# A change to a kernel

A Trainium2 kernel in Tile. Each change is traced through the code before it is run; then its result is given, and at the end why.

## The inputs

From the reference program:

~~~python
D_MODEL = 1024
BATCH = 1
SEQ = 512
DEPTH = 2
GRID_W = 64
CTX_LEN = 256
D_MIX = D_MODEL
CONV_W = D_MIX // 4
CONV_GROUPS = 4
CONV_K = 31
GLA_W = D_MIX // 4
GLA_HEADS = 4
GLA_DV = GLA_W // GLA_HEADS
GLA_DK = GLA_DV // 2
GLA_RANK = 16
GLA_GATE_NORM = 16.0
GLA_CHUNK = 64
ATT_W = D_MIX - CONV_W - GLA_W
HEAD_DIM = 64
N_HEADS = ATT_W // HEAD_DIM
N_KV_HEADS = 2
Q_BLOCK = 128
ROPE_BASE = 10000.0
ROT_FREQS = HEAD_DIM // 4
D_FF = 2816
N_MOD = 9
EPS = 1e-6
IN_SIZES = (CONV_W, CONV_W, GLA_HEADS * GLA_DK, GLA_HEADS * GLA_DK, GLA_W, GLA_W,
            GLA_RANK, GLA_RANK, ATT_W, N_KV_HEADS * HEAD_DIM, N_KV_HEADS * HEAD_DIM)
IN_WIDTH = sum(IN_SIZES)
kernel_name = "hymba_style_conv_gla_gqa_macaron_dit"
_drawn_inputs = setup_inputs
def setup_inputs(seed: int = 0) -> dict:
    key = jax.random.key(seed)
    ks = jax.random.split(key, 20)
    nrm = lambda k, shape, s: jax.random.normal(k, shape, jnp.float32) * s
    D = D_MODEL
    return {
        "x": nrm(ks[0], (BATCH, SEQ, D), 1.0),
        "c": nrm(ks[1], (BATCH, D), 1.0),
        "ctx": nrm(ks[2], (BATCH, CTX_LEN, D), 1.0),
        "c_ctx": nrm(ks[3], (D,), 1.0),
        "w_ada": nrm(ks[4], (DEPTH, D, N_MOD * D), 0.5 * D ** -0.5),
        "b_ada": nrm(ks[5], (DEPTH, N_MOD * D), 0.02),
        "g_norm": 1.0 + nrm(ks[6], (DEPTH, 3, D), 0.02),
        "w_ffn_in": nrm(ks[7], (DEPTH, 2, D, 2 * D_FF), D ** -0.5),
        "w_ffn_out": nrm(ks[8], (DEPTH, 2, D_FF, D), D_FF ** -0.5),
        "w_in": nrm(ks[9], (DEPTH, D, IN_WIDTH), D ** -0.5),
        "w_out": nrm(ks[10], (DEPTH, D_MIX, D), D_MIX ** -0.5),
        "w_dw": nrm(ks[11], (DEPTH, CONV_K, CONV_W), CONV_K ** -0.5),
        "b_dw": nrm(ks[12], (DEPTH, CONV_W), 0.02),
        "conv_norm_g": 1.0 + nrm(ks[13], (DEPTH, CONV_W), 0.02),
        "conv_norm_b": nrm(ks[14], (DEPTH, CONV_W), 0.02),
        "w_gla_gate": nrm(ks[15], (DEPTH, 2, GLA_RANK, GLA_HEADS * GLA_DK), GLA_RANK ** -0.5),
        "b_gla_gate": nrm(ks[16], (DEPTH, 2, GLA_HEADS * GLA_DK), 0.1),
        "gla_norm_g": 1.0 + nrm(ks[17], (DEPTH, GLA_HEADS, GLA_DV), 0.02),
        "q_norm_g": 1.0 + nrm(ks[18], (DEPTH, HEAD_DIM), 0.02),
        "k_norm_g": 1.0 + nrm(ks[19], (DEPTH, HEAD_DIM), 0.02),
    }
def setup_inputs(seed=0):
    import zlib
    import numpy as np
    out = dict(_drawn_inputs(seed))
    spreads = {}
    factors = {'ctx': 2.811,
     'g_norm': 6.318,
     'b_dw': 43.465,
     'conv_norm_g': 64.0,
     'conv_norm_b': 64.0,
     'b_gla_gate': 8.0,
     'gla_norm_g': 8.0,
     'q_norm_g': 8.0,
     'k_norm_g': 8.0}
    for name, (base, spread) in spreads.items():
        noise = np.random.default_rng([zlib.crc32(name.encode()), seed]).standard_normal(out[name].shape)
        drawn = base * np.exp(spread * noise) if base else spread * noise
        out[name] = __import__('jax').numpy.asarray(drawn.astype(out[name].dtype))
    for name, factor in factors.items():
        out[name] = (out[name] * factor).astype(out[name].dtype)
    return out
~~~

## The kernel

This version passes the check below. Parts that the changes do not touch are left out, as marked.

~~~python
import itertools
from contextlib import ExitStack
import concourse.bass as bass
import concourse.tile as tile
from concourse import mybir
from concourse._compat import with_exitstack
F32 = mybir.dt.float32
F32R = mybir.dt.float32r
I32 = mybir.dt.int32
AF = mybir.ActivationFunctionType
ALU = mybir.AluOpType
AX = mybir.AxisListType
PSUM = bass.MemoryType.PSUM
P = 128
D = 1024
KT = D // P
NX = 512
NCT = 256
T = NX + NCT
DEPTH = 2
FT = 22
N_MOD = 9
CONV_K = 31
EPS = 1e-6
TOKW = 416
O_BADA = 0
O_GN = 72
O_WDW = O_GN + 24
O_BDW = O_WDW + 62
O_CNG = O_BDW + 2
O_CNB = O_CNG + 2
O_GLG = O_CNB + 2
O_QN = O_GLG + 2
O_KN = O_QN + 1
O_WG = O_KN + 1
CSTW = O_WG + 256
G_ID = 0
G_CEN = 128
G_UF = 256
G_UB = 384
G_SF = 512
G_SB = 640
G_COS = 768
G_SIN = 1280
G_HM = 1792
G_SEL = 1796
G_ONE = 1798
GLBW = 1800
SEGX = (0, NX)
SEGC = (NX, NCT)
SLOTS = {"A": 8, "B": 6, "C": 4, "D": 2, "E": 5, "F": 3, "G": 4, "v": 1, "q": 2, "m": 2}
@with_exitstack
def backbone_kernel(ctx: ExitStack, tc: tile.TileContext, xT_d, cT_d, wada_d, w1_d, w2_d, wt_d, wk_d, wo_d,
                    cst_d, glb_d, out_d):
    nc = tc.nc
    const = ctx.enter_context(tc.tile_pool(name="const", bufs=1))
    wp = ctx.enter_context(tc.tile_pool(name="wp", bufs=1))
    hp = ctx.enter_context(tc.tile_pool(name="hp", bufs=8))
    sp = ctx.enter_context(tc.tile_pool(name="sp", bufs=1))
    sm = ctx.enter_context(tc.tile_pool(name="sm", bufs=4))
    big = ctx.enter_context(tc.tile_pool(name="big", bufs=2, space=PSUM))
    sml = ctx.enter_context(tc.tile_pool(name="sml", bufs=2, space=PSUM))
    park = ctx.enter_context(tc.tile_pool(name="park", bufs=1, space=bass.MemoryType.DRAM))
    glb = const.tile([P, GLBW], F32, name="glb")
    cst = [const.tile([P, CSTW], F32, name=f"cst{l}") for l in range(DEPTH)]
    mods = [const.tile([P, 2, N_MOD * KT], F32, name=f"mods{l}") for l in range(DEPTH)]
    gs = [const.tile([P, 2, 3 * KT], F32, name=f"gs{l}") for l in range(DEPTH)]
    spad = const.tile([P, KT, 32], F32, name="spad")
    cT = const.tile([P, KT, 2], F32, name="cT")
    ident = glb[:, G_ID:G_ID + P]
    ones = glb[:, G_ONE:G_ONE + 1]
    sel2 = glb[:, G_SEL:G_SEL + 2]
    uf = [glb[:, G_UF:G_UF + P], glb[:, G_UB:G_UB + P]]
    us = [glb[:, G_SF:G_SF + P], glb[:, G_SB:G_SB + P]]
    cen = glb[:, G_CEN:G_CEN + P]
    cos = glb[:, G_COS:G_COS + NX]
    sin = glb[:, G_SIN:G_SIN + NX]
    hm = glb[:, G_HM:G_HM + 4]
    def slot(tag, name, shape=(P, T), dt=F32):
        return sp.tile(list(shape), dt, tag=tag, name=name, bufs=SLOTS[tag])
    def bigt(name):
        return big.tile([P, 1024], F32, tag="big", name=name)
    def smlt(name, shape=(P, 512), tag="sml"):
        return sml.tile(list(shape), F32, tag=tag, name=name, bufs=2 if tag == "sml" else 1)
    def load_split(src, n=1024):
        r = wp.tile([P, 1024], F32, tag="raw", name="raw", bufs=2)
        nc.sync.dma_start(out=r[:, :n], in_=src)
        hi = wp.tile([P, 1024], F32R, tag="whi", name="whi", bufs=3)
        lo = wp.tile([P, 1024], F32R, tag="wlo", name="wlo", bufs=3)
        nc.scalar.copy(out=hi[:, :n], in_=r[:, :n])
        nc.vector.tensor_tensor(out=lo[:, :n], in0=r[:, :n], in1=hi[:, :n].bitcast(F32), op=ALU.subtract)
        return hi, lo
    def split(hi, lo, src):
        nc.scalar.copy(out=hi, in_=src)
        nc.vector.tensor_tensor(out=lo, in0=src, in1=hi.bitcast(F32), op=ALU.subtract)
    def rsqrt(v, n):
        y = sm.tile([P, 12], F32, tag="rsq_y", name="rsq_y")[:, :n]
        nv = sm.tile([P, 12], F32, tag="rsq_n", name="rsq_n")[:, :n]
        a = sm.tile([P, 12], F32, tag="rsq_a", name="rsq_a")[:, :n]
        nc.vector.tensor_scalar(out=y.bitcast(I32), in0=v.bitcast(I32), scalar1=1, scalar2=None,
                                op0=ALU.logical_shift_right)
        nc.vector.tensor_scalar(out=nv, in0=v, scalar1=-0.5, scalar2=None, op0=ALU.mult)
        nc.vector.tensor_scalar(out=y.bitcast(I32), in0=y.bitcast(I32), scalar1=-1.0,
                                scalar2=float(0x5F3759DF), op0=ALU.mult, op1=ALU.add)
        for _ in range(4):
            nc.vector.tensor_tensor(out=a, in0=y, in1=y, op=ALU.mult)
            nc.vector.tensor_tensor(out=a, in0=a, in1=nv, op=ALU.mult)
            nc.vector.scalar_tensor_tensor(out=y, in0=a, scalar=1.5, in1=y, op0=ALU.add, op1=ALU.mult)
        return y
    def ada(l, m0):
        ms = [m for m in (m0, m0 + 1) if m < N_MOD]
        nj = 2 * len(ms)
        ps = smlt("adaps", tag="ao")
        for k in range(KT):
            for j in range(nj):
                r = slot("G", "adaw", (P, 512))
                nc.sync.dma_start(out=r, in_=wada_d[l, ms[j // 2], k, :, (j % 2) * 512:(j % 2 + 1) * 512])
                nc.tensor.matmul(out=ps[32 * j:32 * j + 32, :], lhsT=spad[:, k, :], rhs=r, start=(k == 0),
                                 stop=(k == KT - 1))
            yield
        sb = slot("F", "adasb", (P, 512))
        nc.scalar.copy(out=sb[:32 * nj], in_=ps[:32 * nj])
        pt = smlt("adapt", (P, 4, P))
        for s in range(4):
            nc.tensor.transpose(out=pt[:, s, :32 * nj], in_=sb[:32 * nj, s * P:(s + 1) * P],
                                identity=ident[:32 * nj, :32 * nj])
        for v in range(2):
            dst = mods[l][:, v, m0 * KT:m0 * KT + 4 * nj]
            nc.vector.tensor_tensor(
                out=dst.rearrange("p (j s) -> p j s", s=4),
                in0=pt[:, :, v:32 * nj:32].rearrange("p s j -> p j s"),
                in1=cst[l][:, O_BADA + m0 * KT:O_BADA + m0 * KT + 4 * nj].rearrange("p (j s) -> p j s", s=4),
                op=ALU.add)
        for m in ms:
            for v in range(2):
                d = mods[l][:, v, m * KT:(m + 1) * KT]
                if m % 3 == 1:
                    nc.vector.scalar_tensor_tensor(
                        out=gs[l][:, v, (m // 3) * KT:(m // 3 + 1) * KT], in0=d, scalar=1.0,
                        in1=cst[l][:, O_GN + (m // 3) * KT:O_GN + (m // 3 + 1) * KT],
                        op0=ALU.add, op1=ALU.mult)
                elif m in (2, 8):
                    nc.vector.tensor_scalar(out=d, in0=d, scalar1=0.5, scalar2=None, op0=ALU.mult)
        yield
    def chain(*gens):
        for g in gens:
            yield from g
    def advance(gen, n=1):
        for _ in range(n):
            if next(gen, StopIteration) is StopIteration:
                return
    xt = [None] * KT
    class Norm:
        def __init__(self, l, j):
            self.l, self.j = l, j
            self.acc = slot("v", "acc")
            self.hh = self.hl = None
        def feed(self, seg, k):
            t0, n = seg
            if k == 0:
                nc.scalar.activation(out=self.acc[:, t0:t0 + n], in_=xt[k][:, t0:t0 + n], func=AF.Square)
                return
            s = slot("F", "sq")
            nc.scalar.activation(out=s[:, :n], in_=xt[k][:, t0:t0 + n], func=AF.Square)
            if k < KT - 1:
                nc.vector.tensor_tensor(out=self.acc[:, t0:t0 + n], in0=self.acc[:, t0:t0 + n], in1=s[:, :n],
                                        op=ALU.add)
            else:
                self.finish(seg, s)
        def finish(self, seg, s):
            l, j = self.l, self.j
            t0, n = seg
            v = 0 if t0 < NX else 1
            nt = n // P
            if self.hh is None:
                self.hh = [hp.tile([P, T], F32R, tag="hh", name=f"hh{k}") for k in range(KT)]
                self.hl = [hp.tile([P, T], F32R, tag="hl", name=f"hl{k}") for k in range(KT)]
            st = smlt("st")
            for t in range(nt):
                nc.tensor.matmul(out=st[:, t:t + 1], lhsT=self.acc[:, t0 + t * P:t0 + (t + 1) * P], rhs=ones,
                                 start=True, stop=False)
                nc.tensor.matmul(out=st[:, t:t + 1], lhsT=s[:, t * P:(t + 1) * P], rhs=ones,
                                 start=False, stop=True)
            var = sm.tile([P, 4], F32, tag="var", name="var")
            nc.vector.tensor_scalar(out=var[:, :nt], in0=st[:, :nt], scalar1=1.0 / D, scalar2=EPS,
                                    op0=ALU.mult, op1=ALU.add)
            r = rsqrt(var[:, :nt], nt)
            rb = smlt("rb")
            for t in range(nt):
                nc.tensor.transpose(out=rb[:, t * P:(t + 1) * P], in_=r[:, t:t + 1].to_broadcast([P, P]),
                                    identity=ident)
            for k in range(KT):
                a = slot("E", "nrm")
                nc.vector.tensor_tensor(out=a[:, :n], in0=xt[k][:, t0:t0 + n], in1=rb[:, :n], op=ALU.mult)
                nc.scalar.activation(out=a[:, :n], in_=a[:, :n], func=AF.Identity,
                                     scale=gs[l][:, v, j * KT + k:j * KT + k + 1],
                                     bias=mods[l][:, v, 3 * j * KT + k:3 * j * KT + k + 1])
                split(self.hh[k][:, t0:t0 + n], self.hl[k][:, t0:t0 + n], a[:, :n])
    def mm3(outs, w, m, segs, first, last):
        for o, (t0, n) in zip(outs, segs):
            nc.tensor.matmul(out=o, lhsT=w[0], rhs=m[0][:, t0:t0 + n], start=first, stop=False)
        for o, (t0, n) in zip(outs, segs):
            nc.tensor.matmul(out=o, lhsT=w[0], rhs=m[1][:, t0:t0 + n], start=False, stop=False)
        for o, (t0, n) in zip(outs, segs):
            nc.tensor.matmul(out=o, lhsT=w[1], rhs=m[0][:, t0:t0 + n], start=False, stop=last)
    def add_gated(l, mod, d, seg, o):
        t0, n = seg
        v = 0 if t0 < NX else 1
        x = xt[d][:, t0:t0 + n]
        nc.vector.scalar_tensor_tensor(out=x, in0=o[:, :n], scalar=mods[l][:, v, mod * KT + d:mod * KT + d + 1],
                                       in1=x, op0=ALU.mult, op1=ALU.add)
    def ffn(l, i, nm, segs, fill, per_up, first_up, after, ends):
        j = 2 * i
        hh, hl = nm.hh, nm.hl
        nt = sum(n for _, n in segs)
        def up(f):
            ps = []
            for t in (f, FT + f):
                whi, wlo = load_split(w1_d[l, i, t])
                p = bigt("up")
                ps.append(p)
                for k in range(KT):
                    ks = slice(k * P, (k + 1) * P)
                    mm3([p[:, t0:t0 + n] for t0, n in segs], (whi[:, ks], wlo[:, ks]), (hh[k], hl[k]), segs,
                        k == 0, k == KT - 1)
            a = slot("E", "sil")
            nc.scalar.activation(out=a[:, :nt], in_=ps[0][:, :nt], func=AF.Silu)
            nc.vector.tensor_tensor(out=a[:, :nt], in0=a[:, :nt], in1=ps[1][:, :nt], op=ALU.mult)
            gh = slot("B", "gh", dt=F32R)
            gl = slot("C", "gl", dt=F32R)
            split(gh[:, :nt], gl[:, :nt], a[:, :nt])
            return gh, gl
        def down_seg(w, g, d, seg):
            t0, n = seg
            o = smlt("dn", tag=("sml" if t0 == 0 else "pj"))
            ds = slice(d * P, (d + 1) * P)
            for q in range(len(w)):
                mm3([o[:, :n]], (w[q][0][:, ds], w[q][1][:, ds]), g[q], [seg], q == 0, q == len(w) - 1)
            add_gated(l, 3 * j + 2, d, seg, o)
        def down(c, g, tail):
            w = [load_split(w2_d[l, i, 2 * c + q]) for q in range(2)]
            if not tail:
                for d in range(KT):
                    for seg in segs:
                        down_seg(w, g, d, seg)
            else:
                for seg in ends:
                    for d in range(KT):
                        down_seg(w, g, d, seg)
                        after(seg, d)
        prev = None
        for c in range(FT // 2):
            g = []
            for q in range(2):
                g.append(up(2 * c + q))
                advance(fill, first_up if c == 0 else per_up)
            if prev is not None:
                down(c - 1, prev, False)
            prev = g
        down(FT // 2 - 1, prev, True)
    PJ = ("pj", "ao")
    SWAP = [(i + 16) % 32 for i in range(32)]
    def col(l, o):
        return cst[l][:, o:o + 1]
    def mix(l, nm, last, new_norm, ends):
        hh, hl = nm.hh, nm.hl
        own = [SEGX] if last else [SEGX, SEGC]
        both = [SEGX, SEGC]
        no = sum(n for _, n in own)
        nto = no // P
        def proj(m, segs, evac, step=KT, tags=PJ):
            whi, wlo = load_split(wt_d[l, m])
            for seg in segs:
                p = smlt("pj", tag=tags[next(flip) % len(tags)])
                for k in range(KT):
                    ks = slice(k * P, (k + 1) * P)
                    mm3([p[:, :seg[1]]], (whi[:, ks], wlo[:, ks]), (hh[k], hl[k]), [seg], k == 0, k == KT - 1)
                    if (k + 1) % step == 0 and k < KT - 1:
                        yield
                evac(p[:, :seg[1]], slice(seg[0], seg[0] + seg[1]))
                yield
        flip = itertools.count()
        def run(gen):
            for _ in gen:
                pass
        def stats(src, nt, st):
            st = st[:, :16].rearrange("p (t h) -> p t h", h=2)
            for t in range(nt):
                nc.tensor.matmul(out=st[:, t, :], lhsT=src[:, t * P:(t + 1) * P], rhs=sel2, start=True, stop=True)
            return st
        def inv_rms(st, nt):
            var = sm.tile([P, 12], F32, tag="var12", name="var12")
            nc.vector.tensor_scalar(out=var[:, :2 * nt], in0=st[:, :nt, :].rearrange("p t h -> p (t h)"),
                                    scalar1=1.0 / 64, scalar2=EPS, op0=ALU.mult, op1=ALU.add)
            return rsqrt(var[:, :2 * nt], 2 * nt)
        def spread(r, nt):
            rb = bigt("spread")
            w = slot("F", "rexp", (P, 12, 64))
            nc.scalar.copy(out=w[:, :2 * nt, :], in_=r.unsqueeze(2).to_broadcast([P, 2 * nt, 64]))
            wv = w.rearrange("p a b -> p (a b)")
            for t in range(nt):
                nc.tensor.transpose(out=rb[:, t * P:(t + 1) * P], in_=wv[:, t * P:(t + 1) * P], identity=ident)
            return rb
        pk = park.tile([P, KT, T], F32, name=f"park{l}", tag=f"park{l}")
# ... lines 305 to 308 left out
        gT = slot("C", "gT", (64, T))
        nc.gpsimd.memset(gT[32:64, :], 1.0)
        tb = [bigt("tok") for _ in range(2)]
        tp = [tb[t // 2][:, 512 * (t % 2):512 * (t % 2) + TOKW] for t in range(4)]
# ... lines 313 to 323 left out
        for t in range(6):
# ... lines 325 to 327 left out
            gk = sm.tile([P, 32], F32, tag="gk", name="gk")
# ... lines 329 to 332 left out
        def vtok(t):
            return vt[t // 3][:, t % 3, :]
# ... lines 335 to 343 left out
        def conv_in(c):
            sg = slot("E", "sg")
            cv.append(slot("E", "cacc"))
            def ev_gate(p, s, sg=sg):
                nc.scalar.activation(out=sg[:, s], in_=p, func=AF.Sigmoid)
            def ev_val(p, s, sg=sg, c=c):
                dst = hx[c][:, 15:15 + NX] if s.start == 0 else hc[:, c, 15:15 + NCT]
                nc.vector.tensor_tensor(out=dst, in0=sg[:, s], in1=p, op=ALU.mult)
            run(proj(2 + 2 + c, own, ev_gate))
            run(proj(2 + c, own, ev_val))
        conv_in(0)
        kT = slot("C", "kT")
        run(proj(1, both, lambda p, s: nc.scalar.copy(out=kT[:, s], in_=p)))
        qT = slot("C", "qT")
        run(proj(0, own, lambda p, s: nc.scalar.activation(out=qT[:, s], in_=p, func=AF.Copy, scale=32 ** -0.5)))
        conv_in(1)
        hi_pri = tc.high_priority(offset=1000)
        hi_pri.__enter__()
        la = [slot("B", f"la{i}", (P, 3, 256)) for i in range(2)]
# ... lines 363 to 373 left out
        def lat(t, d):
            return la[t // 3][:, t % 3, d * P:(d + 1) * P]
        kend = [slot("B", f"kend{i}", (P, 3, 2, P)) for i in range(2)]
        for i in range(2):
# ... lines 378 to 390 left out
        for d in range(2):
# ... lines 392 to 396 left out
            dc = sm.tile([P, 12], F32, tag=f"dec{d}", name=f"dec{d}", bufs=1)
# ... lines 398 to 430 left out
        oT = [slot("D", f"oT{a}") for a in range(2)]
# ... lines 432 to 461 left out
        hi_pri.__exit__(None, None, None)
        def rope(x, sh):
            nc.vector.stream_shuffle(out=sh[:, :NX], in_=x[:, :NX], mask=SWAP)
            nc.gpsimd.tensor_tensor(out=sh[:, :NX], in0=sh[:, :NX], in1=sin, op=ALU.mult)
            nc.gpsimd.tensor_tensor(out=x[:, :NX], in0=x[:, :NX], in1=cos, op=ALU.mult)
            nc.vector.tensor_tensor(out=x[:, :NX], in0=x[:, :NX], in1=sh[:, :NX], op=ALU.add)
        def pjt(name):
            return smlt(name, tag=PJ[next(flip) % 2])
        kx = slot("G", "kx")
        tmp = slot("G", "ktmp")
        def ev_k(p, s):
            nc.scalar.activation(out=kx[:, s], in_=p, func=AF.Copy, scale=col(l, O_KN))
            nc.scalar.activation(out=tmp[:, s], in_=p, func=AF.Square)
        run(proj(8, both, ev_k))
        r = inv_rms(stats(tmp, 6, pjt("kst")), 6)
        w = slot("G", "kexp", (P, 12, 64))
        nc.scalar.copy(out=w, in_=r.unsqueeze(2).to_broadcast([P, 12, 64]))
        wv = w.rearrange("p a b -> p (a b)")
        for t0, n in both:
            rb = pjt("krb")
            for t in range(n // P):
                nc.tensor.transpose(out=rb[:, t * P:(t + 1) * P], in_=wv[:, t0 + t * P:t0 + (t + 1) * P],
                                    identity=ident)
            nc.vector.tensor_tensor(out=kx[:, t0:t0 + n], in0=kx[:, t0:t0 + n], in1=rb[:, :n], op=ALU.mult)
        rope(kx, tmp)
        kh = slot("G", "kh", dt=F32R)
        kl = slot("G", "kl", dt=F32R)
        split(kh, kl, kx)
        K2 = []
        for e in range(2):
            pr = []
            for s in (kh, kl):
                t_ = slot("C", "kdup", dt=F32R)
                for g in range(2):
                    nc.gpsimd.dma_start(out=t_[64 * g:64 * g + 64, :], in_=s[64 * e:64 * e + 64, :])
                pr.append(t_)
            K2.append(pr)
        Q2, NRQ = {}, {}
        def queries(m):
            x = slot("G", "qx")
            tmp = slot("G", "qtmp")
            def ev_q(p, s):
                nc.scalar.activation(out=x[:, s], in_=p, func=AF.Copy, scale=col(l, O_QN))
                nc.scalar.activation(out=tmp[:, s], in_=p, func=AF.Square)
            run(proj(9 + m, own, ev_q))
            y = inv_rms(stats(tmp, nto, pjt("qst")), nto)
            r = sm.tile([P, 12], F32, tag=f"rq{m}", name=f"rq{m}", bufs=1)
            nc.vector.tensor_scalar(out=r[:, :2 * nto], in0=y, scalar1=-0.125, scalar2=None, op0=ALU.mult)
            NRQ[m] = r
            rope(x, tmp)
            qh = slot("G", "qh", dt=F32R)
            ql = slot("G", "ql", dt=F32R)
            split(qh[:, :no], ql[:, :no], x[:, :no])
            pr = []
            for e in range(2):
                t_ = slot("B", "qst2", dt=F32R)
                nc.gpsimd.dma_start(out=t_[0:64, :no], in_=qh[64 * e:64 * e + 64, :no])
                nc.gpsimd.dma_start(out=t_[64:128, :no], in_=ql[64 * e:64 * e + 64, :no])
                pr.append(t_)
            Q2[m] = pr
# ... lines 522 to 536 left out
        for a in range(2):
            s_ = slot("E", "sr")
            run(proj(6 + a, own, lambda p, s, s_=s_: nc.scalar.activation(out=s_[:, s], in_=p, func=AF.Silu)))
            sr.append(s_)
        mh = [hp.tile([P, T], F32R, tag="hh", name=f"mh{k}") for k in range(KT)]
        ml = [hp.tile([P, T], F32R, tag="hl", name=f"ml{k}") for k in range(KT)]
        for c in range(2):
            acc = cv[c]
            cp = bigt("cp")
            for t0, n in own:
# ... lines 547 to 564 left out
        pes, pts, sums, aos = {}, {}, {}, {}
        def keys(t):
            ks = both if t < 4 else [SEGC]
            return ks, ks[0][0], sum(n for _, n in ks)
        def scores(m, t, e):
            ks, k0, nk = keys(t)
            if (t, e) == (0, 0):
                sums[m] = sm.tile([P, 12], F32, tag="sums", name="sums", bufs=2)
                aos[m] = slot("D", "ao")
# ... lines 574 to 581 left out
            mn = sm.tile([P, 1], F32, tag="mn", name="mn")
# ... lines 583 to 643 left out
        def out_seg(w, d, seg):
            t0, n = seg
            o = smlt("op", tag=("sml" if t0 == 0 else "pj"))
            for k in range(KT):
                ks = slice(k * P, (k + 1) * P)
                mm3([o[:, :n]], (w[0][:, ks], w[1][:, ks]), (mh[k], ml[k]), [seg], k == 0, k == KT - 1)
            add_gated(l, 5, d, seg, o)
            nx.feed(seg, d)
# ... lines 652 to 657 left out
        for seg in ends:
            for i in range(hold):
                out_seg(ws[i], KT - hold + i, seg)
        return nx
    nc.sync.dma_start(out=cT, in_=cT_d)
    nc.vector.memset(spad, 0.0)
    nc.scalar.activation(out=spad[:, :, 0:2], in_=cT, func=AF.Silu)
    nc.sync.dma_start(out=glb, in_=glb_d)
    for l in range(DEPTH):
        nc.sync.dma_start(out=cst[l], in_=cst_d[l])
    first = ada(0, 0)
    advance(first, 4)
    for k in range(KT):
        xt[k] = slot("A", f"xt{k}")
        nc.sync.dma_start(out=xt[k], in_=xT_d[:, k, :])
    advance(first, 100)
    nm = Norm(0, 0)
    for seg in [SEGX, SEGC]:
        for k in range(KT):
            nm.feed(seg, k)
    HALF = [(0, 256), (256, 256)]
    for l in range(DEPTH):
        last = l == DEPTH - 1
        both = [SEGX, SEGC]
        nxt = Norm(l, 1)
        fill = chain(*[ada(0, m) for m in (2, 4, 6, 8)]) if l == 0 else iter(())
        ffn(l, 0, nm, both, fill, 2, 5, nxt.feed, both)
        advance(fill, 100)
        nm = mix(l, nxt, last, lambda: Norm(l, 2), HALF if last else both)
        if not last:
            nxt = Norm(l + 1, 0)
            fill = chain(*[ada(1, m) for m in (0, 2, 4, 6, 8)])
            ffn(l, 1, nm, both, fill, 2, 2, nxt.feed, both)
            advance(fill, 100)
            nm = nxt
        else:
            def store(seg, d):
                t0, n = seg
                nc.sync.dma_start(out=out_d[:, d, t0:t0 + n], in_=xt[d][:, t0:t0 + n])
            ffn(l, 1, nm, [SEGX], iter(()), 0, 0, store, [SEGX])
def _layout(inputs):
# ... lines 699 to 710 left out
    cols = np.concatenate(
        [ar(512, 768), ar(0, 512), ar(1024, 1280), ar(1824, 1952)]
        + [np.concatenate([1312 + 64 * m + ar(64), 1312 + 64 * (4 + m) + ar(64)]) for m in range(4)])
    wt = g["w_in"][:, :, cols]
    nm = len(cols) // P
    r["wt"] = f(wt.reshape(DEPTH, KT, P, nm, P).transpose(0, 3, 2, 1, 4).reshape(DEPTH, nm, P, D))
    cols = np.concatenate([ar(768, 1024), ar(1952, 2080), ar(1280, 1312)])
# ... lines 718 to 723 left out
    cst = np.zeros((DEPTH, P, CSTW), np.float32)
    for l in range(DEPTH):
# ... lines 726 to 731 left out
        c[:, O_QN] = np.tile(g["q_norm_g"][l], 2)
        c[:, O_KN] = np.tile(g["k_norm_g"][l], 2)
# ... lines 734 to 744 left out
    half = (i[:, None] // 64) == (i[None, :] // 64)
# ... lines 746 to 761 left out
def kernel(**inputs):
# ... lines 763 to 767 left out
    for name, a in _layout(inputs).items():
        arrays[f"in_{name}_dram"] = a
        args.append(nc.dram_tensor(f"in_{name}_dram", a.shape, mybir.dt.from_np(a.dtype), kind="ExternalInput").ap())
    args.append(nc.dram_tensor("out_0_dram", (P, KT, NX), F32, kind="ExternalOutput").ap())
# ... lines 772 to 777 left out
~~~

## The check

Each version is built for the chip and then run in the instruction-level simulator with its race detector on. The run must end, and the outputs must be finite and agree with the reference within bounds. A version can fail by a data race, a semaphore race, a deadlock, NaN or inf, wrong values, a read of memory that it has not written, or a refusal by the build. The simulator fills memory that was never written with NaN and refuses most reads of bytes that still belong to an earlier tile. Tile gives a tile its slot at its first write; tiles of one tag take their slots in the order in which the code first writes them, while other ready work may be reordered; a deadlock over slots is found when the kernel is built. The race detector takes semaphore waits and drains, with what follows from them, as order. Queue order serves between TensorE's matmuls and transposes, except in the row-tile case below; on another engine it does not order a compute instruction's write after an earlier compute instruction's read, whatever the distance. It also counts as data races, when nothing orders them, two engines on one PSUM bank and 32-partition quadrant, reads included; two matmuls from different row tiles of one tiling mode into one bank and quadrant; and two Pool instructions in which different Q7 cores both read or both write the same 16 partitions, the cores being counted from each operand's start partition. A wait on an engine's compute instruction covers its earlier compute instructions. Most reads of SBUF or PSUM bytes last written under another tensor's name are refused, padding included.

## Change 1, to the kernel above

~~~diff
--- before.py
+++ after.py
@@ -48,14 +48,14 @@
 GLBW = 1800
 SEGX = (0, NX)
 SEGC = (NX, NCT)
-SLOTS = {"A": 8, "B": 6, "C": 4, "D": 2, "E": 5, "F": 3, "G": 4, "v": 1, "q": 2, "m": 2}
+HW = T + 2
+SLOTS = {"a": 4, "b": 4, "c": 2, "d": 6, "A": 8, "E": 5, "F": 3, "v": 1, "q": 2, "m": 2}
 @with_exitstack
 def backbone_kernel(ctx: ExitStack, tc: tile.TileContext, xT_d, cT_d, wada_d, w1_d, w2_d, wt_d, wk_d, wo_d,
                     cst_d, glb_d, out_d):
     nc = tc.nc
     const = ctx.enter_context(tc.tile_pool(name="const", bufs=1))
     wp = ctx.enter_context(tc.tile_pool(name="wp", bufs=1))
-    hp = ctx.enter_context(tc.tile_pool(name="hp", bufs=8))
     sp = ctx.enter_context(tc.tile_pool(name="sp", bufs=1))
     sm = ctx.enter_context(tc.tile_pool(name="sm", bufs=4))
     big = ctx.enter_context(tc.tile_pool(name="big", bufs=2, space=PSUM))
@@ -65,8 +65,8 @@
     cst = [const.tile([P, CSTW], F32, name=f"cst{l}") for l in range(DEPTH)]
     mods = [const.tile([P, 2, N_MOD * KT], F32, name=f"mods{l}") for l in range(DEPTH)]
     gs = [const.tile([P, 2, 3 * KT], F32, name=f"gs{l}") for l in range(DEPTH)]
-    spad = const.tile([P, KT, 32], F32, name="spad")
-    cT = const.tile([P, KT, 2], F32, name="cT")
+    sc = const.tile([P, KT, 2], F32, name="sc")
+    one32 = const.tile([P, 32], F32, name="one32")
     ident = glb[:, G_ID:G_ID + P]
     ones = glb[:, G_ONE:G_ONE + 1]
     sel2 = glb[:, G_SEL:G_SEL + 2]
@@ -77,7 +77,11 @@
     sin = glb[:, G_SIN:G_SIN + NX]
     hm = glb[:, G_HM:G_HM + 4]
     def slot(tag, name, shape=(P, T), dt=F32):
-        return sp.tile(list(shape), dt, tag=tag, name=name, bufs=SLOTS[tag])
+        return sp.tile(list(shape), dt, tag=tag, name=name, bufs=SLOTS[tag[0]])
+    def htiles(g, name, n=T):
+        hh = [slot(("aaaacddd"[k]) + g, f"{name}h{k}", (P, n), F32R) for k in range(KT)]
+        hl = [slot(("bbbbcddd"[k]) + g, f"{name}l{k}", (P, n), F32R) for k in range(KT)]
+        return hh, hl
     def bigt(name):
         return big.tile([P, 1024], F32, tag="big", name=name)
     def smlt(name, shape=(P, 512), tag="sml"):
@@ -102,46 +106,79 @@
         nc.vector.tensor_scalar(out=nv, in0=v, scalar1=-0.5, scalar2=None, op0=ALU.mult)
         nc.vector.tensor_scalar(out=y.bitcast(I32), in0=y.bitcast(I32), scalar1=-1.0,
                                 scalar2=float(0x5F3759DF), op0=ALU.mult, op1=ALU.add)
-        for _ in range(4):
+        for _ in range(3):
             nc.vector.tensor_tensor(out=a, in0=y, in1=y, op=ALU.mult)
             nc.vector.tensor_tensor(out=a, in0=a, in1=nv, op=ALU.mult)
             nc.vector.scalar_tensor_tensor(out=y, in0=a, scalar=1.5, in1=y, op0=ALU.add, op1=ALU.mult)
         return y
-    def ada(l, m0):
-        ms = [m for m in (m0, m0 + 1) if m < N_MOD]
-        nj = 2 * len(ms)
-        ps = smlt("adaps", tag="ao")
-        for k in range(KT):
-            for j in range(nj):
-                r = slot("G", "adaw", (P, 512))
-                nc.sync.dma_start(out=r, in_=wada_d[l, ms[j // 2], k, :, (j % 2) * 512:(j % 2 + 1) * 512])
-                nc.tensor.matmul(out=ps[32 * j:32 * j + 32, :], lhsT=spad[:, k, :], rhs=r, start=(k == 0),
-                                 stop=(k == KT - 1))
-            yield
+    def ada_out(l, m, nv, ps, nr, r0):
         sb = slot("F", "adasb", (P, 512))
-        nc.scalar.copy(out=sb[:32 * nj], in_=ps[:32 * nj])
+        nc.scalar.copy(out=sb[:nr], in_=ps[:nr])
         pt = smlt("adapt", (P, 4, P))
         for s in range(4):
-            nc.tensor.transpose(out=pt[:, s, :32 * nj], in_=sb[:32 * nj, s * P:(s + 1) * P],
-                                identity=ident[:32 * nj, :32 * nj])
-        for v in range(2):
-            dst = mods[l][:, v, m0 * KT:m0 * KT + 4 * nj]
+            nc.tensor.transpose(out=pt[:, s, :nr], in_=sb[:nr, s * P:(s + 1) * P], identity=ident[:nr, :nr])
+        for v in range(nv):
+            d = mods[l][:, v, m * KT:(m + 1) * KT]
+            c0, st = r0(v)
             nc.vector.tensor_tensor(
-                out=dst.rearrange("p (j s) -> p j s", s=4),
-                in0=pt[:, :, v:32 * nj:32].rearrange("p s j -> p j s"),
-                in1=cst[l][:, O_BADA + m0 * KT:O_BADA + m0 * KT + 4 * nj].rearrange("p (j s) -> p j s", s=4),
+                out=d.rearrange("p (j s) -> p j s", s=4),
+                in0=pt[:, :, c0:c0 + st + 1:st].rearrange("p s j -> p j s"),
+                in1=cst[l][:, O_BADA + m * KT:O_BADA + (m + 1) * KT].rearrange("p (j s) -> p j s", s=4),
                 op=ALU.add)
-        for m in ms:
-            for v in range(2):
-                d = mods[l][:, v, m * KT:(m + 1) * KT]
-                if m % 3 == 1:
-                    nc.vector.scalar_tensor_tensor(
-                        out=gs[l][:, v, (m // 3) * KT:(m // 3 + 1) * KT], in0=d, scalar=1.0,
-                        in1=cst[l][:, O_GN + (m // 3) * KT:O_GN + (m // 3 + 1) * KT],
-                        op0=ALU.add, op1=ALU.mult)
-                elif m in (2, 8):
-                    nc.vector.tensor_scalar(out=d, in0=d, scalar1=0.5, scalar2=None, op0=ALU.mult)
+            if m % 3 == 1:
+                nc.vector.scalar_tensor_tensor(
+                    out=gs[l][:, v, (m // 3) * KT:(m // 3 + 1) * KT], in0=d, scalar=1.0,
+                    in1=cst[l][:, O_GN + (m // 3) * KT:O_GN + (m // 3 + 1) * KT], op0=ALU.add, op1=ALU.mult)
+            elif m in (2, 8):
+                nc.vector.tensor_scalar(out=d, in0=d, scalar1=0.5, scalar2=None, op0=ALU.mult)
+    def ada(l, m, tags):
+        nv = 1 if l == DEPTH - 1 and m >= 5 else 2
+        ps = None
+        accs = []
+        for half in range(2):
+            acc = [slot("qm"[v], "adacc", (P, 512)) for v in range(nv)]
+            for k in range(KT):
+                r = slot(tags, "adaw", (P, 512))
+                nc.sync.dma_start(out=r, in_=wada_d[l, m, k, :, half * 512:(half + 1) * 512])
+                for v in range(nv):
+                    if k == 0:
+                        nc.vector.tensor_scalar(out=acc[v], in0=r, scalar1=sc[:, k, v:v + 1], scalar2=None,
+                                                op0=ALU.mult)
+                    else:
+                        nc.vector.scalar_tensor_tensor(out=acc[v], in0=r, scalar=sc[:, k, v:v + 1], in1=acc[v],
+                                                       op0=ALU.mult, op1=ALU.add)
+                if k < KT - 1:
+                    yield
+            accs.append(acc)
+            yield
+        ps = smlt("adaps", tag="ao")
+        for half in range(2):
+            for v in range(nv):
+                j = nv * half + v
+                nc.tensor.matmul(out=ps[32 * j:32 * j + 32, :], lhsT=one32, rhs=accs[half][v], start=True, stop=True)
+        ada_out(l, m, nv, ps, 64 * nv, lambda v: (32 * v, 32 * nv))
         yield
+    def ada_first(l):
+        cT = slot("c2", "cT", (P, KT, 2))
+        nc.sync.dma_start(out=cT, in_=cT_d)
+        nc.sync.dma_start(out=cst[l], in_=cst_d[l])
+        nc.sync.dma_start(out=glb[:, :P], in_=glb_d[:, :P])
+        nc.sync.dma_start(out=glb[:, G_ONE:], in_=glb_d[:, G_ONE:])
+        spad = slot("c2", "spad", (P, KT, 32))
+        nc.vector.memset(spad, 0.0)
+        nc.scalar.activation(out=sc, in_=cT, func=AF.Silu)
+        nc.vector.tensor_copy(out=spad[:, :, 0:2], in_=sc)
+        ps = [smlt("adaps", tag=g) for g in ("ao", "pj")]
+        tags = itertools.cycle(["a2"] * 4 + ["b2"] * 4 + ["d2"] * 6 + ["E"] * 5 + ["a1"] * 0)
+        for m in (1, 0):
+            for k in range(KT):
+                for half in range(2):
+                    r = slot(next(tags), "adaw", (P, 512))
+                    nc.sync.dma_start(out=r, in_=wada_d[l, m, k, :, half * 512:(half + 1) * 512])
+                    nc.tensor.matmul(out=ps[m][32 * half:32 * half + 32, :], lhsT=spad[:, k, :], rhs=r,
+                                     start=(k == 0), stop=(k == KT - 1))
+            ada_out(l, m, 2, ps[m], 64, lambda v: (v, 32))
+            yield
     def chain(*gens):
         for g in gens:
             yield from g
@@ -150,12 +187,10 @@
             if next(gen, StopIteration) is StopIteration:
                 return
     xt = [None] * KT
-    class Norm:
-        def __init__(self, l, j):
-            self.l, self.j = l, j
+    class Stats:
+        def __init__(self):
             self.acc = slot("v", "acc")
-            self.hh = self.hl = None
-        def feed(self, seg, k):
+        def square(self, seg, k):
             t0, n = seg
             if k == 0:
                 nc.scalar.activation(out=self.acc[:, t0:t0 + n], in_=xt[k][:, t0:t0 + n], func=AF.Square)
@@ -166,15 +201,11 @@
                 nc.vector.tensor_tensor(out=self.acc[:, t0:t0 + n], in0=self.acc[:, t0:t0 + n], in1=s[:, :n],
                                         op=ALU.add)
             else:
-                self.finish(seg, s)
-        def finish(self, seg, s):
-            l, j = self.l, self.j
+                self.last = s
+        def spread(self, seg):
             t0, n = seg
-            v = 0 if t0 < NX else 1
+            s = self.last
             nt = n // P
-            if self.hh is None:
-                self.hh = [hp.tile([P, T], F32R, tag="hh", name=f"hh{k}") for k in range(KT)]
-                self.hl = [hp.tile([P, T], F32R, tag="hl", name=f"hl{k}") for k in range(KT)]
             st = smlt("st")
             for t in range(nt):
                 nc.tensor.matmul(out=st[:, t:t + 1], lhsT=self.acc[:, t0 + t * P:t0 + (t + 1) * P], rhs=ones,
@@ -189,13 +220,57 @@
             for t in range(nt):
                 nc.tensor.transpose(out=rb[:, t * P:(t + 1) * P], in_=r[:, t:t + 1].to_broadcast([P, P]),
                                     identity=ident)
+            return rb
+    class Norm(Stats):
+        def __init__(self, l, j, g):
+            super().__init__()
+            self.l, self.j, self.g = l, j, g
+            self.hh = None
+        def feed(self, seg, k):
+            self.square(seg, k)
+            if k < KT - 1:
+                return
+            l, j = self.l, self.j
+            t0, n = seg
+            v = 0 if t0 < NX else 1
+            if self.hh is None:
+                self.hh, self.hl = htiles(self.g, "n")
+            rb = self.spread(seg)
             for k in range(KT):
                 a = slot("E", "nrm")
-                nc.vector.tensor_tensor(out=a[:, :n], in0=xt[k][:, t0:t0 + n], in1=rb[:, :n], op=ALU.mult)
-                nc.scalar.activation(out=a[:, :n], in_=a[:, :n], func=AF.Identity,
-                                     scale=gs[l][:, v, j * KT + k:j * KT + k + 1],
-                                     bias=mods[l][:, v, 3 * j * KT + k:3 * j * KT + k + 1])
-                split(self.hh[k][:, t0:t0 + n], self.hl[k][:, t0:t0 + n], a[:, :n])
+                hi, lo = self.hh[k][:, t0:t0 + n], self.hl[k][:, t0:t0 + n]
+                shift = mods[l][:, v, 3 * j * KT + k:3 * j * KT + k + 1]
+                nc.vector.scalar_tensor_tensor(out=a[:, :n], in0=xt[k][:, t0:t0 + n],
+                                               scalar=gs[l][:, v, j * KT + k:j * KT + k + 1], in1=rb[:, :n],
+                                               op0=ALU.mult, op1=ALU.mult)
+                nc.scalar.activation(out=hi, in_=a[:, :n], func=AF.Identity, bias=shift)
+                nc.vector.scalar_tensor_tensor(out=lo, in0=a[:, :n], scalar=shift, in1=hi.bitcast(F32), op0=ALU.add,
+                                               op1=ALU.subtract)
+    class Scale(Stats):
+        def __init__(self, l, j, g, nseg=2):
+            super().__init__()
+            self.l, self.j = l, j
+            o = "21"[int(g) - 1]
+            self.hh, self.hl = htiles(g, "s", HW)
+            self.rb = slot("c" + o, "rb", (P, HW))
+            nc.vector.memset(self.rb[:, NX:NX + 2], 1.0)
+        def shifts(self):
+            for k in range(KT):
+                split(self.hh[k][:, NX:NX + 2], self.hl[k][:, NX:NX + 2],
+                      mods[self.l][:, :, 3 * self.j * KT + k])
+        def feed(self, seg, k):
+            l, j = self.l, self.j
+            t0, n = seg
+            v, c0 = (0, 0) if t0 < NX else (1, 2)
+            x, g = xt[k][:, t0:t0 + n], gs[l][:, v, j * KT + k:j * KT + k + 1]
+            hi, lo = self.hh[k][:, t0 + c0:t0 + c0 + n], self.hl[k][:, t0 + c0:t0 + c0 + n]
+            nc.scalar.activation(out=hi, in_=x, func=AF.Copy, scale=g)
+            nc.vector.scalar_tensor_tensor(out=lo, in0=x, scalar=g, in1=hi.bitcast(F32), op0=ALU.mult,
+                                           op1=ALU.subtract)
+            self.square(seg, k)
+            if k == KT - 1:
+                rb = self.spread(seg)
+                nc.scalar.copy(out=self.rb[:, t0 + c0:t0 + c0 + n], in_=rb[:, :n])
     def mm3(outs, w, m, segs, first, last):
         for o, (t0, n) in zip(outs, segs):
             nc.tensor.matmul(out=o, lhsT=w[0], rhs=m[0][:, t0:t0 + n], start=first, stop=False)
@@ -209,33 +284,44 @@
         x = xt[d][:, t0:t0 + n]
         nc.vector.scalar_tensor_tensor(out=x, in0=o[:, :n], scalar=mods[l][:, v, mod * KT + d:mod * KT + d + 1],
                                        in1=x, op0=ALU.mult, op1=ALU.add)
-    def ffn(l, i, nm, segs, fill, per_up, first_up, after, ends):
+    def ffn(l, i, nm, segs, g, fill, per_up, first_up, after, ends):
         j = 2 * i
-        hh, hl = nm.hh, nm.hl
-        nt = sum(n for _, n in segs)
+        hh, hl, rb = nm.hh, nm.hl, nm.rb
+        o = "21"[int(g) - 1]
+        nt = sum(n for _, n in segs) + 2
+        cols, p0 = ([(0, 386), (386, 384)], 126) if len(segs) == 2 else ([(0, 256), (256, 258)], 256)
         def up(f):
-            ps = []
+            uv = []
             for t in (f, FT + f):
                 whi, wlo = load_split(w1_d[l, i, t])
                 p = bigt("up")
-                ps.append(p)
                 for k in range(KT):
                     ks = slice(k * P, (k + 1) * P)
-                    mm3([p[:, t0:t0 + n] for t0, n in segs], (whi[:, ks], wlo[:, ks]), (hh[k], hl[k]), segs,
-                        k == 0, k == KT - 1)
-            a = slot("E", "sil")
-            nc.scalar.activation(out=a[:, :nt], in_=ps[0][:, :nt], func=AF.Silu)
-            nc.vector.tensor_tensor(out=a[:, :nt], in0=a[:, :nt], in1=ps[1][:, :nt], op=ALU.mult)
-            gh = slot("B", "gh", dt=F32R)
-            gl = slot("C", "gl", dt=F32R)
-            split(gh[:, :nt], gl[:, :nt], a[:, :nt])
+                    mm3([p[:, p0 + t0:p0 + t0 + n] for t0, n in cols], (whi[:, ks], wlo[:, ks]), (hh[k], hl[k]),
+                        cols, k == 0, k == KT - 1)
+                a = slot("E", "upv", (P, HW))
+                nc.vector.tensor_tensor(out=a[:, :nt], in0=p[:, p0:p0 + nt], in1=rb[:, :nt], op=ALU.mult)
+                if t == f:
+                    for v, (t0, n) in enumerate(segs):
+                        c = slice(t0 + 2 * v, t0 + 2 * v + n)
+                        nc.scalar.activation(out=a[:, c], in_=a[:, c], func=AF.Silu, bias=a[:, NX + v:NX + v + 1])
+                uv.append(a)
+            sil, u = uv
+            for v, (t0, n) in enumerate(segs):
+                c = slice(t0 + 2 * v, t0 + 2 * v + n)
+                nc.vector.scalar_tensor_tensor(out=sil[:, c], in0=u[:, c], scalar=u[:, NX + v:NX + v + 1],
+                                               in1=sil[:, c], op0=ALU.add, op1=ALU.mult)
+            gh = slot("a" + o, "gh", (P, HW), F32R)
+            gl = slot("b" + o, "gl", (P, HW), F32R)
+            split(gh[:, :nt], gl[:, :nt], sil[:, :nt])
             return gh, gl
         def down_seg(w, g, d, seg):
             t0, n = seg
             o = smlt("dn", tag=("sml" if t0 == 0 else "pj"))
             ds = slice(d * P, (d + 1) * P)
             for q in range(len(w)):
-                mm3([o[:, :n]], (w[q][0][:, ds], w[q][1][:, ds]), g[q], [seg], q == 0, q == len(w) - 1)
+                mm3([o[:, :n]], (w[q][0][:, ds], w[q][1][:, ds]), g[q], [(t0 if t0 < NX else t0 + 2, n)], q == 0,
+                    q == len(w) - 1)
             add_gated(l, 3 * j + 2, d, seg, o)
         def down(c, g, tail):
             w = [load_split(w2_d[l, i, 2 * c + q]) for q in range(2)]
@@ -262,8 +348,10 @@
     SWAP = [(i + 16) % 32 for i in range(32)]
     def col(l, o):
         return cst[l][:, o:o + 1]
-    def mix(l, nm, last, new_norm, ends):
+    def mix(l, nm, last, gr, new_norm, ends):
         hh, hl = nm.hh, nm.hl
+        o_ = "21"[int(gr) - 1]
+        gB, gC, gG, gD = "d" + o_, "a" + o_, "b" + o_, "c" + o_
         own = [SEGX] if last else [SEGX, SEGC]
         both = [SEGX, SEGC]
         no = sum(n for _, n in own)
@@ -306,7 +394,7 @@
             nc.sync.dma_start(out=pk[:, k, :no], in_=xt[k][:, :no])
         vt = [slot("A", f"vt{i}", (P, 3, 256)) for i in range(2)]
         av = slot("v", "av", (P, 6, P))
-        gT = slot("C", "gT", (64, T))
+        gT = slot(gC, "gT", (64, T))
         nc.gpsimd.memset(gT[32:64, :], 1.0)
         tb = [bigt("tok") for _ in range(2)]
         tp = [tb[t // 2][:, 512 * (t % 2):512 * (t % 2) + TOKW] for t in range(4)]
@@ -352,14 +440,14 @@
             run(proj(2 + 2 + c, own, ev_gate))
             run(proj(2 + c, own, ev_val))
         conv_in(0)
-        kT = slot("C", "kT")
+        kT = slot(gC, "kT")
         run(proj(1, both, lambda p, s: nc.scalar.copy(out=kT[:, s], in_=p)))
-        qT = slot("C", "qT")
+        qT = slot(gC, "qT")
         run(proj(0, own, lambda p, s: nc.scalar.activation(out=qT[:, s], in_=p, func=AF.Copy, scale=32 ** -0.5)))
         conv_in(1)
         hi_pri = tc.high_priority(offset=1000)
         hi_pri.__enter__()
-        la = [slot("B", f"la{i}", (P, 3, 256)) for i in range(2)]
+        la = [slot(gB, f"la{i}", (P, 3, 256)) for i in range(2)]
         for i in range(2):
             z = bigt("z")
             for t in range(3):
@@ -373,7 +461,7 @@
             nc.vector.scalar_tensor_tensor(out=lv, in0=z[:, :T], scalar=0.0, in1=u, op0=ALU.min, op1=ALU.subtract)
         def lat(t, d):
             return la[t // 3][:, t % 3, d * P:(d + 1) * P]
-        kend = [slot("B", f"kend{i}", (P, 3, 2, P)) for i in range(2)]
+        kend = [slot(gB, f"kend{i}", (P, 3, 2, P)) for i in range(2)]
         for i in range(2):
             ep = bigt("ep")
             for t in range(3):
@@ -428,7 +516,7 @@
         attm = [slot("m", f"attm{d}", (P, 4, P)) for d in range(2)]
         for d in range(2):
             nc.gpsimd.memset(attm[d], 0.0)
-        oT = [slot("D", f"oT{a}") for a in range(2)]
+        oT = [slot(gD, f"oT{a}") for a in range(2)]
         for t in range(nto):
             ap_ = bigt("ap").rearrange("p (d h i) -> p d h i", d=2, h=4)
             qb = []
@@ -467,14 +555,14 @@
             nc.vector.tensor_tensor(out=x[:, :NX], in0=x[:, :NX], in1=sh[:, :NX], op=ALU.add)
         def pjt(name):
             return smlt(name, tag=PJ[next(flip) % 2])
-        kx = slot("G", "kx")
-        tmp = slot("G", "ktmp")
+        kx = slot(gG, "kx")
+        tmp = slot(gG, "ktmp")
         def ev_k(p, s):
             nc.scalar.activation(out=kx[:, s], in_=p, func=AF.Copy, scale=col(l, O_KN))
             nc.scalar.activation(out=tmp[:, s], in_=p, func=AF.Square)
         run(proj(8, both, ev_k))
         r = inv_rms(stats(tmp, 6, pjt("kst")), 6)
-        w = slot("G", "kexp", (P, 12, 64))
+        w = slot(gG, "kexp", (P, 12, 64))
         nc.scalar.copy(out=w, in_=r.unsqueeze(2).to_broadcast([P, 12, 64]))
         wv = w.rearrange("p a b -> p (a b)")
         for t0, n in both:
@@ -484,22 +572,22 @@
                                     identity=ident)
             nc.vector.tensor_tensor(out=kx[:, t0:t0 + n], in0=kx[:, t0:t0 + n], in1=rb[:, :n], op=ALU.mult)
         rope(kx, tmp)
-        kh = slot("G", "kh", dt=F32R)
-        kl = slot("G", "kl", dt=F32R)
+        kh = slot(gG, "kh", dt=F32R)
+        kl = slot(gG, "kl", dt=F32R)
         split(kh, kl, kx)
         K2 = []
         for e in range(2):
             pr = []
             for s in (kh, kl):
-                t_ = slot("C", "kdup", dt=F32R)
+                t_ = slot(gC, "kdup", dt=F32R)
                 for g in range(2):
                     nc.gpsimd.dma_start(out=t_[64 * g:64 * g + 64, :], in_=s[64 * e:64 * e + 64, :])
                 pr.append(t_)
             K2.append(pr)
         Q2, NRQ = {}, {}
         def queries(m):
-            x = slot("G", "qx")
-            tmp = slot("G", "qtmp")
+            x = slot(gG, "qx")
+            tmp = slot(gG, "qtmp")
             def ev_q(p, s):
                 nc.scalar.activation(out=x[:, s], in_=p, func=AF.Copy, scale=col(l, O_QN))
                 nc.scalar.activation(out=tmp[:, s], in_=p, func=AF.Square)
@@ -509,12 +597,12 @@
             nc.vector.tensor_scalar(out=r[:, :2 * nto], in0=y, scalar1=-0.125, scalar2=None, op0=ALU.mult)
             NRQ[m] = r
             rope(x, tmp)
-            qh = slot("G", "qh", dt=F32R)
-            ql = slot("G", "ql", dt=F32R)
+            qh = slot(gG, "qh", dt=F32R)
+            ql = slot(gG, "ql", dt=F32R)
             split(qh[:, :no], ql[:, :no], x[:, :no])
             pr = []
             for e in range(2):
-                t_ = slot("B", "qst2", dt=F32R)
+                t_ = slot(gB, "qst2", dt=F32R)
                 nc.gpsimd.dma_start(out=t_[0:64, :no], in_=qh[64 * e:64 * e + 64, :no])
                 nc.gpsimd.dma_start(out=t_[64:128, :no], in_=ql[64 * e:64 * e + 64, :no])
                 pr.append(t_)
@@ -538,8 +626,7 @@
             s_ = slot("E", "sr")
             run(proj(6 + a, own, lambda p, s, s_=s_: nc.scalar.activation(out=s_[:, s], in_=p, func=AF.Silu)))
             sr.append(s_)
-        mh = [hp.tile([P, T], F32R, tag="hh", name=f"mh{k}") for k in range(KT)]
-        ml = [hp.tile([P, T], F32R, tag="hl", name=f"ml{k}") for k in range(KT)]
+        mh, ml = htiles(gr, "m")
         for c in range(2):
             acc = cv[c]
             cp = bigt("cp")
@@ -570,7 +657,7 @@
             ks, k0, nk = keys(t)
             if (t, e) == (0, 0):
                 sums[m] = sm.tile([P, 12], F32, tag="sums", name="sums", bufs=2)
-                aos[m] = slot("D", "ao")
+                aos[m] = slot(gD, "ao")
             s = bigt("s")
             lhs = Q2[m][e][:, t * P:(t + 1) * P]
             for i in range(2):
@@ -659,42 +746,52 @@
             for i in range(hold):
                 out_seg(ws[i], KT - hold + i, seg)
         return nx
-    nc.sync.dma_start(out=cT, in_=cT_d)
-    nc.vector.memset(spad, 0.0)
-    nc.scalar.activation(out=spad[:, :, 0:2], in_=cT, func=AF.Silu)
-    nc.sync.dma_start(out=glb, in_=glb_d)
-    for l in range(DEPTH):
-        nc.sync.dma_start(out=cst[l], in_=cst_d[l])
-    first = ada(0, 0)
-    advance(first, 4)
+    nc.vector.memset(one32, 1.0)
+    nc.vector.memset(mods[DEPTH - 1][:, 1, 5 * KT:], 0.0)
+    first = ada_first(0)
+    next(first)
     for k in range(KT):
         xt[k] = slot("A", f"xt{k}")
         nc.sync.dma_start(out=xt[k], in_=xT_d[:, k, :])
-    advance(first, 100)
-    nm = Norm(0, 0)
+    nm = Scale(0, 0, "1")
     for seg in [SEGX, SEGC]:
         for k in range(KT):
             nm.feed(seg, k)
-    HALF = [(0, 256), (256, 256)]
+    next(first)
+    nm.shifts()
+    nc.sync.dma_start(out=glb[:, P:G_ONE], in_=glb_d[:, P:G_ONE])
+    nc.sync.dma_start(out=cst[1], in_=cst_d[1])
+    def shifted(s):
+        s.shifts()
+        return s
+    both = [SEGX, SEGC]
+    half = [(0, 256), (256, 256)]
+    g = "1"
     for l in range(DEPTH):
         last = l == DEPTH - 1
-        both = [SEGX, SEGC]
-        nxt = Norm(l, 1)
-        fill = chain(*[ada(0, m) for m in (2, 4, 6, 8)]) if l == 0 else iter(())
-        ffn(l, 0, nm, both, fill, 2, 5, nxt.feed, both)
-        advance(fill, 100)
-        nm = mix(l, nxt, last, lambda: Norm(l, 2), HALF if last else both)
+        o = "21"[int(g) - 1]
+        nxt = Norm(l, 1, g)
+        todo = range(2, N_MOD) if l == 0 else (5, 6, 7, 8)
+        fill = chain(*[ada(l, m, "d" + o) for m in todo])
+        ffn(l, 0, nm, both, g, fill, 5 if l == 0 else 3, 9 if l == 0 else 3, nxt.feed, both)
+        advance(fill, 1000)
+        nm = mix(l, nxt, last, g, lambda: shifted(Scale(l, 2, o)), half if last else both)
+        g, o = o, g
         if not last:
-            nxt = Norm(l + 1, 0)
-            fill = chain(*[ada(1, m) for m in (0, 2, 4, 6, 8)])
-            ffn(l, 1, nm, both, fill, 2, 2, nxt.feed, both)
-            advance(fill, 100)
-            nm = nxt
+            fill = chain(*[ada(1, m, "d" + o) for m in range(5)])
+            lazy = []
+            def after(seg, d):
+                if not lazy:
+                    advance(fill, 1000)
+                    lazy.append(shifted(Scale(l + 1, 0, g)))
+                lazy[0].feed(seg, d)
+            ffn(l, 1, nm, both, g, fill, 4, 4, after, both)
+            nm = lazy[0]
         else:
             def store(seg, d):
                 t0, n = seg
                 nc.sync.dma_start(out=out_d[:, d, t0:t0 + n], in_=xt[d][:, t0:t0 + n])
-            ffn(l, 1, nm, [SEGX], iter(()), 0, 0, store, [SEGX])
+            ffn(l, 1, nm, [SEGX], g, iter(()), 0, 0, store, [SEGX])
 def _layout(inputs):
     import numpy as np
     f = np.ascontiguousarray
~~~

### Trace

1. Hunks in order.
- `SLOTS`: tags B, C, D, G and pool `hp` become a1/a2 (4 slots each), b1/b2 (4), c1/c2 (2), d1/d2 (6); `HW` = 770.
- `spad`, `cT` leave `const`; `sc`, `one32` enter.
- `slot` takes bufs from `tag[0]`; `htiles` spreads 16 tiles over a, b, c, d of one group.
- `rsqrt`: 3 Newton steps.
- `ada` accumulates on VectorE into "q"/"m" tiles and reduces with `one32` into PSUM "ao"; new `ada_out`, `ada_first`.
- `Stats`, `Norm`, `Scale`: `Scale` has 770-wide tiles, shift columns 512:514, and `rb` in "c"+o.
- `ffn`: `cols`, `p0` in "big"; `upv` in E; `gh`/`gl` in a/b of the other group.
- `mix`: retagging; `mh, ml = htiles(gr, "m")`.
- Main: split `glb` loads, new order of `ada`, group flip `g`/`o`.

2. SBUF per partition. Before: A8, B6, C4, D2, E5, F3, G4, v1 plus `hp` 16 = 49 slots of 3072 B. After: 8+8+4+12 = 32 group slots plus A8, E5, F3, v1 = 49. The 37 group and E slots grow to 3080 B, 3104 B if padded to 32 B per partition: under 1.2 KiB. `spad` (1024 B) and `cT` (64 B) leave, `sc` (64 B) and `one32` (128 B) enter. Net growth is a few hundred bytes; the size of the other `q` tile lies in left-out lines, so no total is formed. `adacc` is 2048 B, equal to `attm` (4×128×4). PSUM tags stay big 4 banks, sml 2, ao 1, pj 1.

3. Does each group fit? `"aaaacddd"` and `"bbbbcddd"` give a 4, b 4, c 2, d 6, exactly the slot counts. Any further tile in group g waits until the h tiles are released.

4. `ada_first`. `cT` and `spad` hold both c2 slots. `cT` is released after the Silu into `sc`, so `Scale(0,0,"1").rb` in c2 gets a slot while `spad` lives until the m=0 matmuls. The 32 `adaw` tiles cycle over 19 tag entries. m=1 takes a2×4, b2×4, d2×6, E×2; m=0 takes E×3, a2×4, b2×4, d2×5. Each is released by its matmul. `ps[1]` is "pj", `ps[0]` is "ao". `start=(k == 0)` runs twice per bank, on partitions 0:32 and 32:64; the Trainium skill, PSUM — Partial Sum Buffer, states that groups in different quadrants of one bank are independent. `r0` = (v, 32) gives `v:v+33:32`, columns v and v+32, within the 64 written. `ident` comes from `glb[:, :P]`, `ones` from `glb[:, G_ONE:]`, `cst[0]` is loaded there too. m=1 writes `gs[0]` j=0 before `feed` reads it; m=0 precedes `nm.shifts()`.

5. Do the `accs` of `ada` deadlock? half 0 and half 1 each take one "q" and one "m" tile, two per tag, and `SLOTS` gives 2 each. Four matmuls release them; the next `ada` follows in chain order. `adaw` in "d"+o: in ffn 0, o="2", d2 is free. "ao" is used by no ffn tile. With nv=2, j = 2·half+v, `r0` = (32v, 64): columns 0, 64 or 32, 96, stop 97 ≤ 128. With nv=1: columns 0, 32 of nr=64. All rows of a block hold the partition sum, so both picks are right. The `tensor_tensor` has one PSUM input.

6. Are modulations written before their reads in program order? One `ada` gives 7+1+7+1+1 = 17 yields.
- l=0 ffn 0: `add_gated` mod 2 is first read in `down(0)` at c=1. After c=0, 18 advances finish m=2. Total 18+20·5 = 118 of 119 yields. Yields 103–119 belong to m=8; advance 119 comes from `advance(fill, 1000)`, before `mix`. The tail needs m=3, 4, done at 51.
- l=0 ffn 1: 22·4 = 88 ≥ 85; `after` drains anyway. It reads `mods[0]` m=8, written.
- l=1 ffn 0: mod 2, 3, 4 came earlier; 66 of 68 yields, the rest drained before `mix`.
- l=1, nv=1: `shifts` of `Scale(1,2)` reads `mods[1][:, :, 48+k]` for both v; `memset(mods[DEPTH - 1][:, 1, 5 * KT:], 0.0)` covers v=1. `ends` = half keeps v=0 for `gs[1]` j=2 and mod 5. `own` is SEGX only when last.

7. PSUM banks in `up`. Two segments: p0=126, outputs 126:512 (386 columns, bank 0) and 512:896 (bank 1). One segment: p0=256, outputs 256:512 and 512:770. Neither crosses a bank; counts and offsets are even. The read `p[:, p0:p0 + nt]` is 126:896 or 256:770, all written.

8. Column layout. hh columns 0:512 are x tokens, 512:514 the shifts, 514:770 ctx (`c0` = 2). `rb` has 0:512 and 514:770 from `feed`, 512:514 from `memset(..., 1.0)`. In the last ffn nt=514 and `half` fills 0:256, 256:512; nothing beyond 514 is read. Silu writes `a[:, c]` with c = 0:512, 514:770, leaving the bias columns 512, 513 intact. `split(gh[:, :nt], ...)` reads `sil` columns 512:514, written by the `tensor_tensor`. `down_seg` reads 514:770 for ctx. The arithmetic is W(x·g)·r + W·shift, equal to the former product; (u + bias)·silu matches. Three Newton steps from about 3.4% error give 1.7e-3, 5e-6, then fp32 level.

9. Slots in ffn. `prev` holds two `gh`, the current pair two more: 4 in "a"+o and "b"+o. E holds two `upv` per `up`, of 5. In the tail of ffn 0 `Norm.htiles("1")` needs the `Scale` tiles released; their last readers are `up(21)`, earlier in code. With g="2" in ffn 1 of layer 0, `lazy` builds `Scale(1,0,"2")` after `up(21)`; its `rb` takes the second c1 slot. `adaw` sits in d1, freed once `mix` consumed `mh`/`ml`. `self.last` (F) is consumed by `spread` in the same `feed`.

10. `mix`. gB=d (6), gC=a (4), gG=b (4), gD=c (2) match the old counts of B, C, G, D one for one, and nothing else is live in group o on entry: `gh`, `gl`, `rb`, `adaw` are finished. `htiles(gr, "m")` replaces `hh`/`hl` as the `hp` tags did, except that mh[4] and ml[4] share c, and 5..7 share d, in first-write order; all free once the projections end. New risk: `shifted(Scale(...))` writes group-o tiles eagerly (a: `K2`, c: `aos`, d: `Q2`, plus `rb` in "c"+gr held by mh[4], ml[4]). Is `rb` a deadlock? `Scale(l,2,o)` puts `rb` in "c"+gr; its `memset` needs mh[4] or ml[4] released, which happens only after their last reads, in the matmuls of the last `out_seg`. Those matmuls need "sml"/"pj" slots, freed by `add_gated` on VectorE.

11. Following that. The memset gets its slot at its first write, and other ready work may be reordered, so VectorE need not stall behind it. With `ends` in two segments, the first segment's `feed(seg, 7)` runs `spread`, whose PSUM `rb` ("sml") is released only by the copy into `self.rb`, which waits for mh[4]. "sml" has 2 slots: `st` is released by `var`, PSUM `rb` stays held. The second segment, t0 = 512 or 256, uses "pj" in `out_seg`, so its matmuls need no "sml". They finish, mh[4] frees, the memset and copy run. The second `spread` uses the other sml slot for `st`. No cycle forms. In ffn tails `down_seg` follows the same tags. The call site of `new_norm`, `hold`, `scores` and `values` is left out.

12. Weighing. No certain fault follows from the printed lines. The riskiest new access is `self.rb` in "c"+gr during `mix`, closed by `tag=("sml" if t0 == 0 else "pj")`. A slot deadlock or a space refusal remains possible. The forecast is a pass.

Verdict before the run: it passes the check (chance of passing: 66 in 100).

### Result

The version passed the check.

## Why change 1 passed

A near version read memory that it had not written, or went out of bounds:

~~~text
RuntimeError: Attempt to read data for psum tensor adaps_95 (id: 2) accessed memory that's partially uninitialized
~~~

From that version to this one (the hunks that bear on the fault; 5 others are left out):

~~~diff
--- before.py
+++ after.py
@@ -112,6 +112,5 @@
             nc.vector.scalar_tensor_tensor(out=y, in0=a, scalar=1.5, in1=y, op0=ALU.add, op1=ALU.mult)
         return y
-    def ada_out(l, m, nv, ps, r0):
-        nr = 64 * nv
+    def ada_out(l, m, nv, ps, nr, r0):
         sb = slot("F", "adasb", (P, 512))
         nc.scalar.copy(out=sb[:nr], in_=ps[:nr])
@@ -158,9 +157,12 @@
                 j = nv * half + v
                 nc.tensor.matmul(out=ps[32 * j:32 * j + 32, :], lhsT=one32, rhs=accs[half][v], start=True, stop=True)
-        ada_out(l, m, nv, ps, lambda v: (32 * v, 32 * nv))
+        ada_out(l, m, nv, ps, 64 * nv, lambda v: (32 * v, 32 * nv))
         yield
     def ada_first(l):
         cT = slot("c2", "cT", (P, KT, 2))
         nc.sync.dma_start(out=cT, in_=cT_d)
+        nc.sync.dma_start(out=cst[l], in_=cst_d[l])
+        nc.sync.dma_start(out=glb[:, :P], in_=glb_d[:, :P])
+        nc.sync.dma_start(out=glb[:, G_ONE:], in_=glb_d[:, G_ONE:])
         spad = slot("c2", "spad", (P, KT, 32))
         nc.vector.memset(spad, 0.0)
@@ -176,5 +178,6 @@
                     nc.tensor.matmul(out=ps[m][32 * half:32 * half + 32, :], lhsT=spad[:, k, :], rhs=r,
                                      start=(k == 0), stop=(k == KT - 1))
-            ada_out(l, m, 2, ps[m], lambda v: (v, 32))
+            ada_out(l, m, 2, ps[m], 64, lambda v: (v, 32))
+            yield
     def chain(*gens):
         for g in gens:
~~~

The change holds because each `ada_out` call reads only the partitions its caller wrote. `ada_out` serves two layouts of `adaps` and begins with `nc.scalar.copy(out=sb[:nr], in_=ps[:nr])`.

In `ada` the matmuls write `ps[32 * j:32 * j + 32, :]` with `j = nv * half + v`, which is 64·nv partitions, so `64 * nv` is right.

In `ada_first` both conditioning vectors sit in columns 0:2 of `spad`. The matmuls write `ps[m][32 * half:32 * half + 32, :]`, partitions 0:64 only, although nv is 2. The line that keeps it right is `ada_out(l, m, 2, ps[m], 64, lambda v: (v, 32))`.

The near version computed `nr = 64 * nv` inside `ada_out`. For `ada_first` that gave 128, so the copy read partitions 64:128, which no matmul had written. The message names the PSUM tensor `adaps_95` as partially uninitialized. It does not name the instruction; that is likely this copy on the first trip, m = 1.

The rule comes from the check and the message: most reads of SBUF or PSUM bytes not written under the tile's name are refused, this copy's too, even when `r0` never picks them later. The earlier passing kernel was protected by `ps[:32 * nj]`, tied to the `nj` blocks written. Behaviour on the chip: not run.

The trace in hindsight. Steps 4 and 5 decided it: "within the 64 written" and "nr=64" compare the columns picked with the partitions written. Step 4 tested the `r0` columns and did not quote the copy `ps[:nr]`, where the near version broke. Step 12 ranked `self.rb` as the riskiest access instead.

The counts of 49 slots, 118 of 119 yields and 66 of 68 yields, and the output ends 512, 896 and 770 in the "big" tile, all recompute.

Step 2 formed no space total. Steps 10 and 11 rested on left-out lines: the call of `new_norm`, `hold`, `scores`, `values`. The pass settles both open doubts for the build: no space refusal and no slot deadlock.

To carry over. When one evacuation helper serves two producers with different PSUM layouts, count the partitions each caller's matmuls write and compare them with the extent of the helper's first copy, not only with the columns picked later.
